# A change to a kernel

A Trainium2 kernel in raw Bass. Each change is traced through the code before it is run; then its result is given, and at the end why.

## The inputs

From the reference program:

~~~python
D_MODEL = 1024
BATCH = 1
SEQ = 256
DEPTH = 2
D_MIX = D_MODEL
MLA_HEADS = 8
NOPE_DIM = 64
ROPE_DIM = 32
V_DIM = 64
QK_DIM = NOPE_DIM + ROPE_DIM
Q_RANK = 256
KV_RANK = 128
MLA_WIDTH = MLA_HEADS * V_DIM
LRU_WIDTH = D_MIX - MLA_WIDTH
LRU_BLOCKS = 8
LRU_BLOCK = LRU_WIDTH // LRU_BLOCKS
CONV_WIDTH = 4
LRU_C = 8.0
IN_SPLITS = (Q_RANK, Q_RANK + KV_RANK, Q_RANK + KV_RANK + ROPE_DIM,
             Q_RANK + KV_RANK + ROPE_DIM + LRU_WIDTH)
IN_COLS = Q_RANK + KV_RANK + ROPE_DIM + 2 * LRU_WIDTH
D_FF = 2816
N_EXPERTS = 8
TOP_K = 2
D_FF_EXPERT = 3584
N_DENSE = (DEPTH + 1) // 2
N_MOE = DEPTH // 2
ROPE_THETA = 10000.0
Q_BLOCK = 128
EPS = 1e-6
kernel_name = "hymba_mla_rglru_moe_adaln_trunk"
~~~

The reference program's inputs, by name, type and shape:

~~~text
x: float32 [1, 256, 1024]
c: float32 [1, 1024]
positions: int32 [1, 256]
w_ada: float32 [2, 2, 1024, 3072]
b_ada: float32 [2, 2, 3072]
norm_gain: float32 [2, 2, 1024]
w_in: float32 [2, 1024, 1440]
latent_gain: float32 [2, 384]
w_q_up: float32 [2, 256, 768]
w_kv_up: float32 [2, 128, 1024]
q_gain: float32 [2, 96]
k_gain: float32 [2, 96]
conv_w: float32 [2, 4, 512]
conv_b: float32 [2, 512]
w_a: float32 [2, 8, 64, 64]
b_a: float32 [2, 512]
w_x: float32 [2, 8, 64, 64]
b_x: float32 [2, 512]
lru_lambda: float32 [2, 512]
out_gain: float32 [2, 1024]
w_out: float32 [2, 1024, 1024]
ffn_w_gate: float32 [1, 1024, 2816]
ffn_w_up: float32 [1, 1024, 2816]
ffn_w_down: float32 [1, 2816, 1024]
router_w: float32 [1, 1024, 8]
moe_w_gate: float32 [1, 8, 1024, 3584]
moe_w_up: float32 [1, 8, 1024, 3584]
moe_w_down: float32 [1, 8, 3584, 1024]
~~~

## The kernel

This version passes the check below. Parts that the changes do not touch are left out, as marked.

~~~python
from contextlib import ExitStack
import numpy as np
import concourse.bass as bass
from concourse import mybir
from concourse.alu_op_type import AluOpType as ALU
F32 = mybir.dt.float32
F32R = mybir.dt.float32r
I32 = mybir.dt.int32
U32 = mybir.dt.uint32
ACT = mybir.ActivationFunctionType
AX = mybir.AxisListType.X
P = 128
# ... lines 13 to 17 left out
EFT = 4
SLOTS = 7
SPLITS = 3
# ... lines 21 to 25 left out
def trunk(nc, x_in, c_in, pos_in, w_ada, b_ada, norm_gain, w_in, latent_gain, w_q_up, w_kv_up, q_gain, k_gain,
          conv_w, conv_b, w_a, b_a, w_x, b_x, lru_lambda, out_gain, w_out, ffn_gate, ffn_up, ffn_down,
          router_w, moe_gate, moe_up, moe_down, out):
    _, SEQ, D = x_in.shape
# ... lines 30 to 42 left out
    NE = router_w.shape[2]
    D_FFE = moe_gate.shape[3]
    LAT = Q_RANK + KV_RANK + ROPE
    NT = SEQ // P
    KD = D // P
# ... lines 48 to 50 left out
    EW = EFT * P
    ECHUNKS = D_FFE // EW
# ... lines 53 to 56 left out
    with ExitStack() as ctx:
        def sb(name, cols, dt=F32):
            return ctx.enter_context(nc.sbuf_tensor(name, [P, cols], dt))
# ... lines 60 to 64 left out
        def sem(name):
            if name not in sems:
                sems[name] = ctx.enter_context(nc.semaphore(name))
            return sems[name]
        ps = ctx.enter_context(nc.psum_tensor("ps", [P, 8, 512], F32))
        PIECE = KD * EW
        HALFP = PIECE // 2
        arena = sb("arena", SLOTS * PIECE)
        CELL = 3 * D
        CELLS = SLOTS * PIECE // CELL
        WORK0 = 3
        work = arena[:, WORK0 * CELL:CELLS * CELL]
        x = sb("x", NT * D)[:, :].rearrange("p (t d) -> p t d", t=NT)
        hT, hTr = (v[:, :].rearrange("p (k n) -> p k n", k=KD) for v in two_views("hT", KD * SEQ))
        F, Fr = two_views("F", 3724)
        ident = sb("ident", P)
        ones = sb("ones", P)
        zero = sb("zero", 2)
        iota = sb("iota", SEQ)
        colA = sb("colA", 126)
        colB = sb("colB", 96)
        adav = sb("adav", 4 * 24)[:, :].rearrange("p (a n) -> p a n", a=4)
        adaA = sb("adaA", 4 * KD)[:, :].rearrange("p (a n) -> p a n", a=4)
        cact = sb("cact", KD)
        hb = sb("hb", 16)
        m2ls = sb("m2ls", 2 * LT)
        st = sb("st", 48)
        rs = sb("rs", 48)
        mx = sb("mx", 2 * H)
        den = sb("den", 2 * H)
# ... lines 95 to 101 stand in the diff
        tokens, tokensr = two_views("tokens", 3 * D)
        def part(buf, at, *dims):
            n = int(np.prod(dims))
            v = buf[:, at:at + n]
            if len(dims) == 1:
                return v
            names = "abcd"[:len(dims)]
            return v.rearrange(f"p ({' '.join(names)}) -> p {' '.join(names)}",
                               **{k: d for k, d in zip(names[1:], dims[1:])})
        xn = part(F, 0, NT, D)
        gr = part(F, 0, LT, SEQ)
        cT = part(F, 1024, 3, SEQ)
        xp = part(F, 1792, LT, SEQ + TAPS - 1)
        mask = part(F, 2828, SEQ)
        gains = part(F, 3084, 4, QK)
        cs = part(F, 3468, NT, 2, HALF)
        rw = part(F, 3532, KD, NE)
        tri = part(F, 3596, P)
# ... lines 120 to 144 left out
        f_tg = part(F, 0, FT * SEQ)
        f_hid = part(F, FT * SEQ, FT * SEQ)
        hh = part(tokensr, 0, KD, SEQ)
        hl = hTr
        fh = part(tokensr, KD * SEQ, 2, FT * SEQ)
        fl = part(Fr, 2 * FT * SEQ, 2, FT * SEQ)
        hTh = part(tokensr, 0, KD, P)
        hTl = part(tokensr, KD * P, KD, P)
        fTh = part(tokensr, 2 * KD * P, EFT, P)
        fTl = part(tokensr, (2 * KD + EFT) * P, EFT, P)
        hnat = part(F, 0, NT, D)
        e_tg = part(F, 2048, EW)
        e_hid = part(F, 2560, EW)
        sel = part(F, 3072, NT, P)
        swT = part(F, 3328, NT * P)
        ynat = hT[:, 0:KD // 2, :].rearrange("p k n -> p (k n)")
        gate_cols = ynat.rearrange("p (k n) -> p k n", k=KD)
        gate_row = hT[:, KD // 2:KD, :].rearrange("p k n -> p (k n)")
        pos_i = sb("pos_i", NT, I32)
        pos_f = sb("pos_f", NT)
# ... lines 165 to 168 left out
        SPLIT0, TOKENS = CELLS, CELLS + 2 * SPLITS * HALFP // CELL
        def place(cell, cols):
            if cell < CELLS:
                return arena[:, cell * CELL:cell * CELL + cols]
            if cell < TOKENS:
                return split[:, (cell - SPLIT0) * CELL:(cell - SPLIT0) * CELL + cols]
# ... lines 175 to 178 left out
        units.append(("d", CHUNKS - 1))
        fills = [("ada", 0, k, c, []) for k, c in enumerate((0, 1, 2, 4, 5, 6, 7, 8))]
        fills += [("win", 0, i, SPLIT0 + i, []) for i in range(4)]
# ... lines 182 to 204 stand in the diff
            ("wout", 1, 1, 10, []),
            ("wout", 1, 2, 11, []),
        ]
        pieces = [("g", 0), ("u", 0)]
        for c in range(1, ECHUNKS):
            pieces += [("g", c), ("u", c), ("d", c - 1)]
        pieces.append(("d", ECHUNKS - 1))
        NP = len(pieces)
        HP = 2 * NP
        assert NP % SLOTS == 0 and HP % SPLITS == 0
        for i in range(SLOTS):
            fills.append(("moe", 0, i, None, {0: [("z_done", 2)], 2: [("rg_ps", 2)], 3: [("wout_done", 2)]}.get(i, [])))
        n_dma = {"ada": 1, "win": 1, "wout": 1, "small": 6}
        landed, total = {}, {}
        for kind, a, i, cell, _ in fills:
            if kind in n_dma:
                total[cell] = total.get(cell, 0) + 16 * n_dma[kind]
                landed[kind, a, i] = (cell, total[cell])
        def fill_sem(cell):
            return sem("small_in" if cell is None else f"place{cell}_in")
        def wait_fill(eng, kind, a, i):
            cell, value = landed[kind, a, i]
            eng.wait_ge(fill_sem(cell), value)
            return cell
# ... lines 229 to 248 stand in the diff
                at = piece_slot(i) * PIECE
                es = bass.ds(e, 1)
                if kind == "d":
                    src = moe_down[0, es, c * EW:(c + 1) * EW, :].rearrange("e (f p) n -> p (e f) n", p=P)
                    dst = part(arena, at, EFT, D)
                else:
                    w = moe_gate if kind == "g" else moe_up
# ... lines 256 to 262 stand in the diff
                    piece(i, 0)
                    continue
                if kind == "ffn":
                    f = slice(i * FW, (i + 1) * FW)
                    for u, src, dims in (("g", ffn_gate[0][:, f].rearrange("(k p) f -> p k f", p=P), (KD, FW)),
                                         ("u", ffn_up[0][:, f].rearrange("(k p) f -> p k f", p=P), (KD, FW)),
                                         ("d", ffn_down[0][f, :].rearrange("(f p) n -> p f n", p=P), (FT, D))):
                        sp.dma_start(part(unit(u, i), 0, *dims), src).then_inc(sem(f"ffn_{u}{i % 3}_in"), 16)
                    continue
                s = fill_sem(cell)
                if kind == "ada":
                    sp.dma_start(place(cell, 3 * D), w_ada[a // 2, a % 2, i * P:(i + 1) * P, :]).then_inc(s, 16)
                elif kind == "win":
                    sp.dma_start(part(place(cell, 2 * IN_COLS), 0, 2, IN_COLS),
                                 w_in[a, i * 2 * P:(i + 1) * 2 * P, :].rearrange("(k p) n -> p k n", p=P))\
                        .then_inc(s, 16)
                elif kind == "wout":
                    n = min(3, KD - 3 * i)
                    sp.dma_start(part(place(cell, n * D), 0, n, D),
                                 w_out[a, i * 3 * P:(i * 3 + n) * P, :].rearrange("(k p) n -> p k n", p=P))\
                        .then_inc(s, 16)
                else:
                    sp.dma_start(wq, w_q_up[a].rearrange("(k p) n -> p k n", p=P)).then_inc(s, 16)
                    sp.dma_start(wkv, w_kv_up[a]).then_inc(s, 16)
                    for g, w in enumerate((w_a, w_x)):
                        pair = w[a].rearrange("(i two) r c -> two r i c", two=2)
                        for two in range(2):
                            r = slice(64 * two, 64 * two + 64)
# ... lines 291 to 304 stand in the diff
        @block.gpsimd
        def _(pool):
            g = nc.gpsimd
            g.memset(ident[:, :], 0.0).then_inc(sem("g0"), 1)
            g.memset(ones[:, :], 1.0).then_inc(sem("g0"), 1)
            g.memset(zero[:, :], 0.0).then_inc(sem("g0"), 1)
            g.memset(tri, 1.0).then_inc(sem("g0"), 1)
            g.memset(mask, 0.0).then_inc(sem("g0"), 1)
            for i, f in enumerate(inv_freq):
                g.memset(ivf[:, i:i + 1], f).then_inc(sem("g0"), 1)
            pool.wait_ge(sem("g0"), 5 + HALF)
            g.affine_select(out=ident[:, :], in_=ident[:, :], compare_op=ALU.not_equal, fill=1.0, base=0,
# ... lines 317 to 321 left out
            g.iota(iota[:, :], pattern=[[1, SEQ]], base=0, channel_multiplier=0,
                   allow_small_or_imprecise_dtypes=True).then_inc(sem("consts"), 1)
            def ada(a):
                for k in range(KD):
                    w = place(wait_fill(pool, "ada", a, k), 3 * D)
                    n = (a - 1) * KD + k
                    if k == 0:
                        g.tensor_scalar(w, w, cact[:, 0:1], 0.0, ALU.mult, ALU.add).then_inc(sem("ada_step1"), 1)
                    else:
                        g.tensor_scalar(w, w, cact[:, k:k + 1], 0.0, ALU.mult, ALU.add).then_inc(sem("g_prod"), 1)
                        pool.wait_ge(sem("g_prod"), n - a + 1)
                        g.tensor_tensor(w, w, prev, ALU.add).then_inc(sem("ada_step1"), 1)
                    pool.wait_ge(sem("ada_step1"), n + 1)
# ... lines 335 to 354 left out
        def _(pe):
            mm = nc.tensor.matmul
            tr = nc.tensor.transpose
            def ada_reduce(a):
                if a == 0:
                    pe.wait_ge(sem("ada_step0"), KD)
                else:
                    pe.wait_ge(sem("ada_step1"), KD * a)
# ... lines 363 to 365 left out
                last.then_inc(sem("ada_red"), 1)
# ... lines 367 to 383 left out
            def mixer(l):
# ... lines 385 to 388 left out
                parts = [part(place(wait_fill(pe, "win", l, i), 2 * IN_COLS), 0, 2, IN_COLS) for i in range(4)]
                def win(k, a, b):
# ... lines 391 to 404 left out
                last.then_inc(sem("z_done"), 1)
# ... lines 406 to 482 left out
                parts = [part(place(wait_fill(pe, "wout", l, i), 3 * D), 0, 3, D) for i in range(3)]
# ... lines 484 to 488 left out
                last.then_inc(sem("wout_done"), 1)
# ... lines 490 to 493 left out
            def dense():
                norm_transposes(1)
                def triple(out_, w, xh, xl, first, last_):
                    h, lo = (s[:, w[0], w[1]:w[1] + P] for s in (wh, wl))
                    mm(out_, h, xh, start=first, stop=False, skip_group_check=True)
                    mm(out_, h, xl, start=False, stop=False, skip_group_check=True)
                    return mm(out_, lo, xh, start=False, stop=last_, skip_group_check=True)
# ... lines 501 to 525 left out
            def experts():
# ... lines 527 to 530 left out
                for t in range(NT):
                    for k in range(KD):
                        last = mm(ps[:, 4, t * NE:(t + 1) * NE], hT[:, k, t * P:(t + 1) * P], rw[:, k, :],
                                  start=(k == 0), stop=(k == KD - 1))
                last.then_inc(sem("lg_ps"), 1)
                for t in range(NT):
                    for j in range(KD):
                        last = tr(ps[:, 2 * t + j // 4, (j % 4) * P:(j % 4 + 1) * P], hT[:, j, t * P:(t + 1) * P],
                                  ident[:, :])
                last.then_inc(sem("hnat_ps"), 1)
                pe.wait_ge(sem("chosen"), 1)
                mm(ps[:, 5, 0:NE], tri, rs[:, 0:NE], start=True, stop=True)
                mm(ps[:, 5, NE:2 * NE], ones[:, :], rs[:, 0:NE], start=True, stop=False)
                mm(ps[:, 5, NE:2 * NE], tri, rs[:, NE:2 * NE], start=False, stop=True)
                mm(ps[:, 6, 0:NE], ones[:, :], rs[:, 0:NE], start=True, stop=False)
                mm(ps[:, 6, 0:NE], ones[:, :], rs[:, NE:2 * NE], start=False, stop=True).then_inc(sem("rank_ps"), 1)
                pe.wait_ge(sem("hnat"), 2)
                pe.wait_ge(sem("meta"), 1)
                pe.wait_ge(sem("gate_cols"), 1)
                for j in range(KD):
                    last = mm(ps[:, 6 + j // 4, (j % 4) * P:(j % 4 + 1) * P], gate_cols[:, j, :], ident[:, :],
# ... lines 552 to 578 stand in the diff
                    mm(out_, xh, h, start=first, stop=False, skip_group_check=True)
                    mm(out_, xh, lo, start=False, stop=False, skip_group_check=True)
                    return mm(out_, xl, h, start=False, stop=last_, skip_group_check=True)
                for j in range(HP):
                    kind, c = pieces[j // 2]
# ... lines 584 to 589 stand in the diff
                    if kind == "d":
                        for f in range(EFT // 2):
                            ff = half * EFT // 2 + f
                            for n in range(2):
                                last = triple(ps[:, 4 + n, :], fTh[:, ff, :], fTl[:, ff, :],
                                              (j % SPLITS, f * D + n * 512), 512, c == 0 and ff == 0,
                                              c == ECHUNKS - 1 and ff == EFT - 1)
                    else:
                        for k in range(KD // 2):
                            kk = half * KD // 2 + k
# ... lines 600 to 618 stand in the diff
            tr(ps[:, 0, 0:126], rowsA[0:126, :], ident[0:126, 0:126])
            tr(ps[:, 0, P:P + 96], rowsB[0:96, :], ident[0:96, 0:96]).then_inc(sem("cols_ps"), 1)
            pe.wait_ge(sem("cols_in"), 1)
# ... lines 622 to 628 left out
        def _(act):
            A = nc.scalar.activation
            r = rowsA
            s = sem("rowsA_in")
# ... lines 633 to 648 left out
            A(cact[:, :], colA[:, C0:C0 + KD], ACT.Tanh, scale=0.5).then_inc(sem("a_set"), 1)
            A(m2ls[:, :], colA[:, LM:LM + 8], ACT.Abs).then_inc(sem("a_set"), 1)
            act.wait_ge(sem("a_set"), 2)
            A(m2ls[:, :], m2ls[:, :], ACT.Exp, scale=-1.0).then_inc(sem("a_set"), 1)
            act.wait_ge(sem("ang"), 1)
            A(cs.rearrange("p t i n -> p i t n"), ang, ACT.Sin).then_inc(sem("cs"), 1)
            roots = [0]
            def root(n):
                roots[0] += 1
                act.wait_ge(sem("ms"), roots[0])
                A(rs[:, 0:n], st[:, 0:n], ACT.Sqrt).then_inc(sem("root"), 1)
            def norm(n, meanwhile=None):
# ... lines 661 to 664 left out
                for t in range(NT):
                    A(xn[:, t, :], x[:, t, :], ACT.Square, accum_out=st[:, t:t + 1]).then_inc(sem("ss_n"), 1)
# ... lines 667 to 680 left out
            def mixer(l):
# ... lines 682 to 690 left out
                A(xp[:, :, TAPS - 1:], bank2(6).rearrange("p (i n) -> p i n", i=LT), ACT.Copy).then_inc(sem("xp"), 1)
                act.wait_ge(sem("rec_ps"), 2 * l + 2)
                A(gr, bank2(0).rearrange("p (i n) -> p i n", i=LT), ACT.Copy).then_inc(sem("rec_sb"), 1)
                act.wait_ge(sem("rec_sb"), l + 1)
                A(lq, gr, ACT.Square).then_inc(sem("g_sq"), 1)
# ... lines 696 to 716 left out
                A(lq, lq, ACT.Tanh, scale=GELU_B).then_inc(sem("g_tanh"), 1)
# ... lines 718 to 741 left out
                A(PT[:, 1, :, :].rearrange("p h n -> p (h n)"), bank2(2), ACT.Copy).then_inc(sem("pT_a"), 1)
                act.wait_ge(sem("pT_ps"), 2 * l + 2)
                A(PT[:, 0, :, :].rearrange("p h n -> p (h n)"), bank2(0), ACT.Copy).then_inc(sem("pT_a"), 1)
                act.wait_ge(sem("lq_free"), l + 1)
                A(lq, la, ACT.Sqrt).then_inc(sem("lroot"), 1)
                act.wait_ge(sem("rec"), l + 1)
                A(la, lx, ACT.Square).then_inc(sem("recsq"), 1)
                act.wait_ge(sem("o_sb"), l + 1)
                for t in range(NT):
                    last = A(PT[:, t, 0:H // 2, :].rearrange("p h n -> p (h n)"),
# ... lines 752 to 756 left out
                A(rbc, rbc, ACT.Sqrt).then_inc(sem("rbc_root"), 1)
                act.wait_ge(sem("onT_ps"), l + 1)
                for i in range(2):
                    last = A(mT[:, i, :], ps[:, 0, i * SEQ:(i + 1) * SEQ], ACT.Copy,
                             scale=colA[:, OG + 8 * l + i:OG + 8 * l + i + 1])
                last.then_inc(sem("mT_a"), 1)
                act.wait_ge(sem("wout_done"), l + 1)
                gate_evac(2 * l)
            def dense():
                def high(n):
                    kind, c = units[n]
# ... lines 768 to 778 stand in the diff
                        .then_inc(sem("hh"), 1)
                for n, (kind, c) in enumerate(units):
                    if kind == "u":
                        act.wait_ge(sem("f_wused"), n + 1)
                        A(f_tg, ps[:, 2 * (c % 2), :], ACT.Tanh, scale=0.5).then_inc(sem("f_tanh"), 1)
                        act.wait_ge(sem("f_hid"), c + 1)
                        A(fh[:, c % 2, :], f_hid, ACT.Copy).then_inc(sem("fh"), 1)
                    if n + SPLITS < len(units):
                        high(n + SPLITS)
                act.wait_ge(sem("f_wused"), len(units))
                gate_evac(1)
            def experts():
                norm(3)
                act.wait_ge(sem("hnat_ps"), 1)
                A(hnat[:, 0, :], bank2(0), ACT.Copy).then_inc(sem("hnat"), 1)
# ... lines 794 to 818 stand in the diff
                        A(e_tg, ps[:, 2 * (c % 2), :], ACT.Tanh, scale=0.5).then_inc(sem("e_tanh"), 1)
                    if j in turn_after:
# ... lines 821 to 828 stand in the diff
                    dense()
                else:
                    experts()
        @block.vector
        def _(dve):
            v = nc.vector
            chain = [0]
            def link(ins):
                chain[0] += 1
                ins.then_inc(sem("dve"), 1)
                dve.wait_ge(sem("dve"), chain[0])
# ... lines 840 to 855 left out
            for i in range(KD):
                w = place(wait_fill(dve, "ada", 0, i), 3 * D)
# ... lines 858 to 901 left out
            def norm(n, meanwhile=None):
# ... lines 903 to 909 left out
                for a in ((0,), (1,), (2, 3), ())[n]:
                    dve.wait_ge(sem("ada_red"), a + 1)
# ... lines 912 to 948 left out
            def mixer(l):
# ... lines 950 to 1047 left out
                v.tensor_copy(PT[:, 2, :, :].rearrange("p h n -> p (h n)"), bank2(4)).then_inc(sem("pT_d"), 1)
# ... lines 1049 to 1083 left out
                dve.wait_ge(sem("mT_a"), l + 1)
                v.tensor_copy(mark[:, 9:10], cact[:, 0:1]).then_inc(sem("mT"), 1)
                dve.wait_ge(sem("wout_done"), l + 1)
                residual(2 * l)
# ... lines 1088 to 1093 stand in the diff
                dve.wait_ge(sem("hT_dve"), 2)
                for half in range(2):
                    hs = slice(4 * half, 4 * half + 4)
                    dve.wait_ge(sem("hh"), half + 1)
                    v.tensor_tensor(hl[:, hs, :], hT[:, hs, :], hh[:, hs, :].bitcast(F32), ALU.subtract)\
                        .then_inc(sem("hl"), 1)
                low(1)
                low(2)
                for n, (kind, c) in enumerate(units):
                    if kind == "u":
# ... lines 1104 to 1110 left out
                        v.tensor_tensor(fl[:, c % 2, :], f_hid, fh[:, c % 2, :].bitcast(F32), ALU.subtract)\
# ... lines 1112 to 1116 left out
            def experts():
# ... lines 1118 to 1138 left out
                v.tensor_copy(hnat[:, 1, :], bank2(2)).then_inc(sem("hnat"), 1)
# ... lines 1140 to 1143 left out
                for t in range(NT):
                    one = part(F, 2584 + 64 * t, 2, 8)
                    link(v.tensor_scalar(one[:, 1, :], one[:, 1, :], st[:, 8 + t:9 + t], None, ALU.mult))
                    link(v.scalar_tensor_tensor(out=wts[:, t, :], in0=one[:, 0, :], scalar=st[:, 10 + t:11 + t],
                                                in1=one[:, 1, :], op0=ALU.mult, op1=ALU.add))
                dve.wait_ge(sem("rank_ps"), 1)
                pm = posm.rearrange("p t e -> p (t e)")
                link(v.scalar_tensor_tensor(out=pm, in0=ps[:, 5, 0:NT * NE], scalar=1.0, in1=rs[:, 0:NT * NE],
                                            op0=ALU.add, op1=ALU.mult))
                link(v.tensor_scalar(pm, pm, -1.0, None, ALU.add))
                cnt = part(F, 2700, NE)
                tmp = part(F, 2708, NE)
                inc = part(F, 2716, NE)
                per = part(F, 2724, NE)
                link(v.tensor_copy(cnt, ps[:, 6, 0:NE]))
# ... lines 1159 to 1217 stand in the diff
                        b = 2 * (c % 2)
                        v.scalar_tensor_tensor(out=e_tg, in0=e_tg, scalar=1.0, in1=ps[:, b, :], op0=ALU.add,
                                               op1=ALU.mult).then_inc(sem("e_mid"), 1)
                        dve.wait_ge(sem("e_mid"), p * ECHUNKS + c + 1)
                        v.scalar_tensor_tensor(out=e_hid, in0=e_tg, scalar=0.5, in1=ps[:, b + 1, :], op0=ALU.mult,
                                               op1=ALU.mult).then_inc(sem("e_hid"), 1)
                    if j in turn_after:
                        c = turn_after[j]
                        dve.wait_ge(sem("fT_hi"), p * ECHUNKS + c + 1)
# ... lines 1227 to 1242 stand in the diff
                    dense()
                else:
                    experts()
# ... lines 1246 to 1248 left out
def kernel(**inputs):
# ... lines 1250 to 1253 left out
    for name in _INS:
        a = np.ascontiguousarray(inputs[name])
        arrays[f"in_{name}"] = a
        args.append(nc.dram_tensor(f"in_{name}", a.shape, mybir.dt.from_np(a.dtype), kind="ExternalInput").ap())
    shape = arrays["in_x"].shape
    args.append(nc.dram_tensor("out_x", shape, F32, kind="ExternalOutput").ap())
# ... lines 1260 to 1262 left out
~~~

## The check

Each version is built for the chip and then run in the instruction-level simulator with its race detector on. The run must end, and the outputs must be finite and agree with the reference within bounds. A version can fail by a data race, a semaphore race, a deadlock, NaN or inf, wrong values, a read of memory that it has not written, or a refusal by the build. The simulator fills memory that was never written with NaN and refuses most reads of bytes that still belong to an earlier tile.

## Change 1, to the kernel above

~~~diff
--- before.py
+++ after.py
@@ -95,7 +95,7 @@
         mark = sb("mark", 16)
         posm = sb("posm", NT * NE)[:, :].rearrange("p (t e) -> p t e", t=NT)
         wts = sb("wts", NT * NE)[:, :].rearrange("p (t e) -> p t e", t=NT)
-        meta = sb("meta", 2 * 2 * NE + 1, I32)
+        meta = sb("meta", 2 * (2 * NE + 1) + 1, I32)
         split, splitr = two_views("split", 2 * SPLITS * HALFP)
         wh = splitr[:, 0:SPLITS * HALFP].rearrange("p (s n) -> p s n", s=SPLITS)
         wl = splitr[:, SPLITS * HALFP:].rearrange("p (s n) -> p s n", s=SPLITS)
@@ -182,23 +182,23 @@
         fills += [("small", 0, 0, None, [("wbd_zero", 1)])]
         fills += [("ada", 1, k, c, w) for k, (c, w) in enumerate((
             (TOKENS, []), (0, [("ada_step0", 2)]), (1, [("ada_step0", 3)]), (2, [("ada_step0", 4)]),
-            (TOKENS, [("ada_step1", 2)]), (0, [("ada_step1", 3)]), (9, [("z_done", 1)]), (12, [("z_done", 1)])))]
-        fills += [("wout", 0, 0, 1, [("ada_step1", 4)]), ("wout", 0, 1, 2, [("ada_step1", 5)]),
-                  ("wout", 0, 2, 0, [("ada_step1", 7)])]
-        ada2 = [("ada", 2, k, c, w) for k, (c, w) in enumerate((
-            (11, [("z_done", 1)]), (10, [("z_done", 1)]), (TOKENS, [("ada_step1", 6)]), (0, [("wout_done", 1)]),
-            (1, [("ada_red", 2)]), (2, [("wout_done", 1)]), (0, [("ada_step1", 13)]), (1, [("ada_step1", 14)])))]
-        ada3 = [("ada", 3, k, (2, 0)[k % 2], [("ada_step1", 15 + k if k < 2 else 16 + k)]) for k in range(KD)]
+            (0, [("ada_step1", 3)]), (1, [("ada_step1", 4)]), (2, [("ada_step1", 5)]), (0, [("ada_step1", 6)])))]
+        fills += [("wout", 0, i, SPLIT0 + i, [("z_done", 1)]) for i in range(3)]
+        fills += [("ada", 2, k, c, w) for k, (c, w) in enumerate((
+            (1, [("ada_step1", 7)]), (2, [("ada_step1", 8)]), (12, []), (1, [("ada_step1", 10)]),
+            (2, [("ada_step1", 11)]), (12, [("ada_step1", 12)]), (1, [("ada_step1", 13)]), (2, [("ada_step1", 14)])))]
+        ada3 = [("ada", 3, k, (1, 0)[k % 2], [("ada_step1", 16) if k == 0 else ("ada_red", 2) if k == 1 else
+                                              ("ada_step1", 16 + k)]) for k in range(KD)]
         ffn = [("ffn", 0, c, WORK0 + 2 * (c % 3),
                 [("f_lo", units.index(("d", c - 3)) + 1) if c >= 3 else ("wout_done", 1)]) for c in range(CHUNKS)]
-        fills += ada2[:3] + [ffn[0], ada2[3], ffn[1], ada2[4], ada2[5], ffn[2], ada2[6], ada2[7]]
+        fills += ffn[:3]
         for c in range(3, CHUNKS):
             fills += [ffn[c], ada3[c - 3]]
         assert CHUNKS - 3 == KD
         fills += [
-            ("win", 1, 0, 2, [("ada_step1", 24)]),
+            ("win", 1, 0, 1, [("ada_step1", 24)]),
             ("win", 1, 1, 6, [("f_lo", 3 * CHUNKS)]),
-            ("win", 1, 2, 1, [("ada_red", 3)]),
+            ("win", 1, 2, 2, [("ada_red", 3)]),
             ("win", 1, 3, 0, [("ada_red", 4)]),
             ("small", 1, 0, None, [("wbd_zero", 2)]),
             ("wout", 1, 0, 9, [("f_wused", 3 * CHUNKS)]),
@@ -229,20 +229,25 @@
         def unit(kind, c):
             at = (WORK0 + 2 * (c % 3)) * CELL + "gud".index(kind) * HALFP
             return arena[:, at:at + HALFP]
+        TABLE = 2 * NE + 1
+        COUNT = 2 * TABLE
         def piece_slot(i):
             return i % SLOTS
         def piece_half(j):
+            j = j % HP
             at = piece_slot(j // 2) * PIECE + (j % 2) * HALFP
             return arena[:, at:at + HALFP]
         def bank2(b, n=2):
             return ps[:, b:b + n, :].rearrange("p b n -> p (b n)")
         up_done = {c: 2 * pieces.index(("u", c)) + 1 for c in range(ECHUNKS)}
-        turn_after = {up_done[c] + 2: c for c in range(ECHUNKS)}
+        turn_after = {up_done[c] + (2 if c < ECHUNKS - 1 else 1): c for c in range(ECHUNKS)}
+        GATHER_AFTER = up_done[ECHUNKS - 1]
+        SWT_AFTER = SPLIT_H_AFTER = GATHER_AFTER + 2
+        assert (ECHUNKS - 1) % 2 == 0
         silu_after = {j: c for c, j in up_done.items()}
         block = ctx.enter_context(nc.Block())
         @block.sync
         def _(sp):
-            sp.wait_ge(sem("rowsA_in"), 16 * 9)
             sp.dma_start(x[:, :, :], x_in[0].rearrange("(t p) d -> p t d", p=P)).then_inc(sem("x_in"), 16)
             def piece(i, e):
                 kind, c = pieces[i]
@@ -256,7 +261,9 @@
                     src = w[0, es, :, c * EW:(c + 1) * EW].rearrange("e (k p) f -> p (e k) f", p=P)
                     dst = part(arena, at, KD, EW)
                 sp.dma_start(dst, src).then_inc(sem(f"piece{piece_slot(i)}_in"), 16)
-            for kind, a, i, cell, waits in fills:
+            for n, (kind, a, i, cell, waits) in enumerate(fills):
+                if n == 1:
+                    sp.wait_ge(sem("rowsA_in"), 16 * 9)
                 for name, value in waits:
                     sp.wait_ge(sem(name), value)
                 if kind == "moe":
@@ -291,14 +298,19 @@
                             sp.dma_start(wbd[r, g, :, r], pair[two]).then_inc(s, 16)
             def rest(p, e, n0, n1):
                 for i in range(n0, n1):
-                    sp.wait_ge(sem("w_lo"), p * HP + 2 * (i - SLOTS) + 2)
+                    n = i + (pieces[min(i + 1, NP - 1)] == ("d", 0))
+                    if pieces[i] != ("d", 0):
+                        sp.wait_ge(sem("w_lo"), p * HP + 2 * (n - SLOTS) + 2)
                     piece(i, e)
             rest(0, 0, SLOTS, NP)
             sp.wait_ge(sem("meta"), 1)
-            passes = sp.value_load(meta[0:1, 4 * NE:4 * NE + 1], min_val=NE, max_val=2 * NE)
+            passes = sp.value_load(meta[0:1, COUNT:COUNT + 1], min_val=NE, max_val=2 * NE)
+            AHEAD = (SPLITS + 1) // 2
+            rest(1, sp.value_load(meta[0:1, 1:2], min_val=0, max_val=NE - 1), 0, AHEAD)
             with sp.Fori(1, passes) as p:
-                e = sp.value_load(meta[0:1, bass.ds(p, 1)], min_val=0, max_val=NE - 1)
-                rest(p, e, 0, NP)
+                e, e_next = (sp.value_load(meta[0:1, bass.ds(q, 1)], min_val=0, max_val=NE - 1) for q in (p, p + 1))
+                rest(p, e, AHEAD, NP)
+                rest(p + 1, e_next, 0, AHEAD)
             sp.wait_ge(sem("x_final"), 1)
             sp.dma_start(out[0].rearrange("(t p) d -> p t d", p=P), x[:, :, :]).then_inc(sem("out"), 16)
             sp.wait_ge(sem("out"), 16)
@@ -552,27 +564,41 @@
                               start=True, stop=True)
                 last.then_inc(sem("gate_ps"), 1)
                 pe.wait_ge(sem("gate_row"), 1)
-                for i in range(SPLITS + 1):
-                    mm(ps[:, 7, 0:1], ident[:, :], zero[:, 0:1], start=True, stop=True)\
-                        .then_inc(sem("w_used" if i else "spread_ps"), 1)
-                passes = pe.value_load(meta[0:1, 4 * NE:4 * NE + 1], min_val=NE, max_val=2 * NE)
+                for i in range(SPLITS):
+                    mm(ps[:, 7, 0:1], ident[:, :], zero[:, 0:1], start=True, stop=True).then_inc(sem("w_used"), 1)
+                gather(0)
+                weights(0)
+                passes = pe.value_load(meta[0:1, COUNT:COUNT + 1], min_val=NE, max_val=2 * NE)
                 with pe.Fori(0, passes) as p:
                     one_pass(p)
-            def one_pass(p):
-                pe.wait_ge(sem("x_add"), p + 1)
+                spread(passes, 0)
+                spread(passes, 1)
+            def gather(p):
                 pe.wait_ge(sem("sel"), 2 * p + 1)
-                mm(ps[:, 6, 0:1], ident[:, :], zero[:, 0:1], start=True, stop=True)
+                mm(ps[:, 2, 0:1], ident[:, :], zero[:, 0:1], start=True, stop=True)
                 for k in range(KD):
                     for t in range(NT):
-                        last = mm(ps[:, k // 4, (k % 4) * P:(k % 4 + 1) * P], hnat[:, t, k * P:(k + 1) * P],
+                        last = mm(ps[:, 2 + k // 4, (k % 4) * P:(k % 4 + 1) * P], hnat[:, t, k * P:(k + 1) * P],
                                   sel[:, t, :], start=(t == 0), stop=(t == NT - 1))
                     if k % 4 == 3:
                         last.then_inc(sem("gath_ps"), 1)
+            def weights(p):
                 pe.wait_ge(sem("sel"), 2 * p + 2)
                 mm(ps[:, 7, 0:1], ident[:, :], zero[:, 0:1], start=True, stop=True)
                 for t in range(NT):
-                    last = tr(ps[:, 6, t * P:(t + 1) * P], sel[:, t, :], ident[:, :])
+                    last = tr(ps[:, 7, t * P:(t + 1) * P], sel[:, t, :], ident[:, :])
                 last.then_inc(sem("swT_ps"), 1)
+            def spread(p, t):
+                pe.wait_ge(sem("y_sb"), p + 1)
+                if t == 0:
+                    pe.wait_ge(sem("hT_lo"), 2 * p + 2)
+                pe.wait_ge(sem("x_add"), 2 * p + t + 1)
+                mm(ps[:, 2, 0:1], ident[:, :], zero[:, 0:1], start=True, stop=True)
+                for half in range(2):
+                    last = mm(ps[:, 2 + half, :], swT[:, t * P:(t + 1) * P], ynat[:, half * 512:(half + 1) * 512],
+                              start=True, stop=True)
+                last.then_inc(sem("spread_ps"), 1)
+            def one_pass(p):
                 def triple(out_, xh, xl, at, n, first, last_):
                     b, c0 = at
                     h, lo = wh[:, b, c0:c0 + n], wl[:, b, c0:c0 + n]
@@ -584,6 +610,8 @@
                     half = j % 2
                     if kind == "g" and c == 0:
                         pe.wait_ge(sem("hT_lo"), 2 * p + half + 1)
+                    if kind == "g" and c == 1 and half == 0:
+                        pe.wait_ge(sem("x_add"), 2 * p + 3)
                     if kind == "d" and half == 0:
                         pe.wait_ge(sem("fT_lo"), p * ECHUNKS + c + 1)
                     pe.wait_ge(sem("w_lo"), p * HP + j + 1)
@@ -600,19 +628,20 @@
                             last = triple(ps[:, 2 * (c % 2) + (kind == "u"), :], hTh[:, kk, :], hTl[:, kk, :],
                                           (j % SPLITS, k * EW), EW, kk == 0, kk == KD - 1)
                     last.then_inc(sem("w_used"), 1)
+                    if j in (0, 2):
+                        spread(p, j // 2)
+                    if j == GATHER_AFTER:
+                        gather(p + 1)
                     if j in turn_after:
                         c = turn_after[j]
                         pe.wait_ge(sem("e_hid"), p * ECHUNKS + c + 1)
+                        if c == 1:
+                            pe.wait_ge(sem("swT"), p + 1)
                         for f in range(EFT):
                             last = tr(ps[:, 6 + c % 2, f * P:(f + 1) * P], e_hid[:, f * P:(f + 1) * P], ident[:, :])
                         last.then_inc(sem("fT_ps"), 1)
-                pe.wait_ge(sem("swT"), p + 1)
-                pe.wait_ge(sem("y_sb"), p + 1)
-                for i in range(4):
-                    t, half = i // 2, i % 2
-                    last = mm(ps[:, i, :], swT[:, t * P:(t + 1) * P], ynat[:, half * 512:(half + 1) * 512],
-                              start=True, stop=True)
-                    last.then_inc(sem("spread_ps"), 1)
+                    if j == SWT_AFTER:
+                        weights(p + 1)
             pe.wait_ge(sem("consts"), 1)
             pe.wait_ge(sem("rowsA_in"), 16 * 9)
             pe.wait_ge(sem("rowsB_in"), 16)
@@ -768,11 +797,8 @@
                     act.wait_ge(sem(f"ffn_{kind}{c % 3}_in"), 16 * (c // 3 + 1))
                     if n >= SPLITS:
                         act.wait_ge(sem("f_wused"), n - SPLITS + 1)
-                    else:
-                        act.wait_ge(sem("ada_step1"), 11)
                     A(wh[:, n % SPLITS, :], unit(kind, c), ACT.Copy).then_inc(sem("f_hi"), 1)
                 norm(1, lambda: [high(n) for n in range(SPLITS)])
-                act.wait_ge(sem("ada_step1"), 12)
                 for half, ready in enumerate(("hT_act", "hT_dve")):
                     act.wait_ge(sem(ready), 2)
                     A(hh[:, 4 * half:4 * half + 4, :], hT[:, 4 * half:4 * half + 4, :], ACT.Copy)\
@@ -794,25 +820,29 @@
                 act.wait_ge(sem("w_dif"), 1)
                 A(st[:, 8:10], st[:, 8:10], ACT.Exp).then_inc(sem("w_exp"), 1)
                 act.wait_ge(sem("meta"), 1)
-                passes = act.value_load(meta[0:1, 4 * NE:4 * NE + 1], min_val=NE, max_val=2 * NE)
+                passes = act.value_load(meta[0:1, COUNT:COUNT + 1], min_val=NE, max_val=2 * NE)
+                for j in range(SPLITS):
+                    high(0, j)
+                high_h(0)
                 with act.Fori(0, passes) as p:
                     one_pass(p)
-            def one_pass(p):
-                def high(j):
-                    i = j // 2
-                    act.wait_ge(sem(f"piece{piece_slot(i)}_in"), 16 * (NP // SLOTS * p + i // SLOTS + 1))
-                    act.wait_ge(sem("w_used"), p * HP + j + 1)
-                    A(wh[:, j % SPLITS, :], piece_half(j), ACT.Copy).then_inc(sem("w_hi"), 1)
-                high(0)
-                high(1)
+            def high(p, j):
+                i = j // 2
+                n = NP // SLOTS * p + i // SLOTS + 1
+                act.wait_ge(sem(f"piece{piece_slot(i)}_in"), 16 * n)
+                act.wait_ge(sem("w_used"), p * HP + j + 1)
+                A(wh[:, j % SPLITS, :], piece_half(j), ACT.Copy).then_inc(sem("w_hi"), 1)
+            def high_h(p):
                 for half in range(2):
                     act.wait_ge(sem("gath_ps"), 2 * p + half + 1)
-                    A(hTh[:, half * 4:half * 4 + 4, :].rearrange("p k n -> p (k n)"), ps[:, half, :], ACT.Copy)\
+                    A(hTh[:, half * 4:half * 4 + 4, :].rearrange("p k n -> p (k n)"), ps[:, 2 + half, :], ACT.Copy)\
                         .then_inc(sem("hT_hi"), 1)
-                act.wait_ge(sem("swT_ps"), p + 1)
-                A(swT, ps[:, 6, 0:NT * P], ACT.Copy).then_inc(sem("swT"), 1)
-                high(2)
+            def one_pass(p):
                 for j in range(HP):
+                    if j == 3:
+                        act.wait_ge(sem("spread_ps"), 2 * p + 2)
+                        act.wait_ge(sem("swT_ps"), p + 1)
+                        A(swT, ps[:, 7, 0:NT * P], ACT.Copy).then_inc(sem("swT"), 1)
                     if j in silu_after:
                         c = silu_after[j]
                         act.wait_ge(sem("w_used"), p * HP + j + 1 + SPLITS)
@@ -821,8 +851,9 @@
                         act.wait_ge(sem("fT_ps"), p * ECHUNKS + turn_after[j] + 1)
                         A(fTh.rearrange("p k n -> p (k n)"), ps[:, 6 + turn_after[j] % 2, :], ACT.Copy)\
                             .then_inc(sem("fT_hi"), 1)
-                    if j + SPLITS < HP:
-                        high(j + SPLITS)
+                    if j == SPLIT_H_AFTER:
+                        high_h(p + 1)
+                    high(p, j + SPLITS)
             for l in range(DEPTH):
                 mixer(l)
                 if l == 0:
@@ -1088,6 +1119,8 @@
             def dense():
                 def low(n):
                     dve.wait_ge(sem("f_hi"), n + 1)
+                    if n in (1, 2):
+                        dve.wait_ge(sem("ada_step1"), 15)
                     v.tensor_tensor(wl[:, n % SPLITS, :], unit(*units[n]), wh[:, n % SPLITS, :].bitcast(F32),
                                     ALU.subtract).then_inc(sem("f_lo"), 1)
                 norm(1, lambda: low(0))
@@ -1159,59 +1192,76 @@
                 link(v.tensor_scalar(per, cnt, float(P), 1.0, ALU.is_gt, ALU.add))
                 link(v.tensor_scalar(tmp, per, 0.0, 1.0, ALU.mult, ALU.add))
                 link(v.tensor_tensor_scan(inc, tmp, per, 0.0, ALU.mult, ALU.add))
-                link(v.tensor_copy(meta[:, 4 * NE:], inc[:, NE - 1:NE]))
+                link(v.tensor_copy(meta[:, COUNT:], inc[:, NE - 1:NE]))
                 link(v.tensor_tensor(inc, inc, per, ALU.subtract))
-                started = part(F, 2740, 2 * NE, NE)
-                starts = part(F, 2900, 2 * NE, NE)
-                pass_of = iota[:, 0:2 * NE].unsqueeze(2).broadcast_to([P, 2 * NE, NE])
-                link(v.tensor_tensor(started, inc.unsqueeze(1).broadcast_to([P, 2 * NE, NE]), pass_of, ALU.is_le))
-                link(v.tensor_tensor(starts, started, inc.unsqueeze(1).broadcast_to([P, 2 * NE, NE]), ALU.mult))
-                expert_of = part(F, 3040, 2 * NE)
-                first_of = part(F, 3056, 2 * NE)
+                started = part(F, 2732, TABLE, NE)
+                starts = part(F, 2872, TABLE, NE)
+                pass_of = iota[:, 0:TABLE].unsqueeze(2).broadcast_to([P, TABLE, NE])
+                link(v.tensor_tensor(started, inc.unsqueeze(1).broadcast_to([P, TABLE, NE]), pass_of, ALU.is_le))
+                link(v.tensor_tensor(starts, started, inc.unsqueeze(1).broadcast_to([P, TABLE, NE]), ALU.mult))
+                expert_of = part(F, 3012, TABLE)
+                first_of = part(F, 3032, TABLE)
                 link(v.tensor_reduce(expert_of, started, AX, ALU.add))
                 link(v.tensor_reduce(first_of, starts, AX, ALU.max))
                 link(v.tensor_scalar(expert_of, expert_of, -1.0, None, ALU.add))
-                link(v.tensor_tensor(first_of, iota[:, 0:2 * NE], first_of, ALU.subtract))
+                link(v.tensor_tensor(first_of, iota[:, 0:TABLE], first_of, ALU.subtract))
                 link(v.tensor_scalar(first_of, first_of, 1.0, None, ALU.min))
-                link(v.tensor_copy(meta[:, 0:2 * NE], expert_of))
-                link(v.tensor_copy(meta[:, 2 * NE:4 * NE], first_of))
+                link(v.tensor_copy(meta[:, 0:TABLE], expert_of))
+                link(v.tensor_copy(meta[:, TABLE:COUNT], first_of))
                 v.tensor_copy(mark[:, 14:15], cact[:, 0:1]).then_inc(sem("meta"), 1)
                 for j in range(KD):
                     last = v.tensor_scalar(gate_cols[:, j, :], ones[:, :], adav[:, 3, 16 + j:17 + j], None, ALU.mult)
                 last.then_inc(sem("gate_cols"), 1)
                 dve.wait_ge(sem("gate_ps"), 1)
                 v.tensor_copy(gate_row, bank2(6)).then_inc(sem("gate_row"), 1)
+                v.memset(swT, 0.0)
+                v.memset(ynat, 0.0).then_inc(sem("y_sb"), 1)
                 v.tensor_copy(mark[:, 2:3], cact[:, 0:1]).then_inc(sem("x_add"), 1)
-                passes = dve.value_load(meta[0:1, 4 * NE:4 * NE + 1], min_val=NE, max_val=2 * NE)
+                select(0)
+                low(0, 0)
+                low_h(0)
+                low(0, 1)
+                low(0, 2)
+                passes = dve.value_load(meta[0:1, COUNT:COUNT + 1], min_val=NE, max_val=2 * NE)
                 with dve.Fori(0, passes) as p:
-                    e = dve.value_load(meta[0:1, bass.ds(p, 1)], min_val=0, max_val=NE - 1)
-                    second = dve.value_load(meta[0:1, bass.ds(p + 2 * NE, 1)], min_val=0, max_val=1)
-                    one_pass(p, e, second)
-                dve.wait_ge(sem("x_add"), passes + 1)
+                    one_pass(p)
+                add(passes, 0)
+                add(passes, 1)
+                dve.wait_ge(sem("x_add"), 2 * passes + 3)
                 v.tensor_copy(mark[:, 15:16], cact[:, 0:1]).then_inc(sem("x_final"), 1)
-            def one_pass(p, e, second):
-                def low(j):
-                    dve.wait_ge(sem("w_hi"), p * HP + j + 1)
-                    v.tensor_tensor(wl[:, j % SPLITS, :], piece_half(j), wh[:, j % SPLITS, :].bitcast(F32),
-                                    ALU.subtract).then_inc(sem("w_lo"), 1)
-                slots = iota[:, bass.ds(second * P, P)]
-                dve.wait_ge(sem("spread_ps"), 4 * p + 1)
-                for t in range(NT):
-                    last = v.tensor_scalar(sel[:, t, :], slots, posm[:, t, bass.ds(e, 1)], None, ALU.is_equal)
-                last.then_inc(sem("sel"), 1)
-                low(0)
+            def low(p, j):
+                dve.wait_ge(sem("w_hi"), p * HP + j + 1)
+                v.tensor_tensor(wl[:, j % SPLITS, :], piece_half(j), wh[:, j % SPLITS, :].bitcast(F32),
+                                ALU.subtract).then_inc(sem("w_lo"), 1)
+            def low_h(p):
                 for half in range(2):
                     dve.wait_ge(sem("hT_hi"), 2 * p + half + 1)
-                    v.tensor_tensor(hTl[:, half * 4:half * 4 + 4, :].rearrange("p k n -> p (k n)"), ps[:, half, :],
+                    v.tensor_tensor(hTl[:, half * 4:half * 4 + 4, :].rearrange("p k n -> p (k n)"),
+                                    ps[:, 2 + half, :],
                                     hTh[:, half * 4:half * 4 + 4, :].rearrange("p k n -> p (k n)").bitcast(F32),
                                     ALU.subtract).then_inc(sem("hT_lo"), 1)
-                for t in range(NT):
-                    last = v.tensor_scalar(sel[:, t, :], slots, posm[:, t, bass.ds(e, 1)],
-                                           wts[:, t, bass.ds(e, 1)], ALU.is_equal, ALU.mult)
-                last.then_inc(sem("sel"), 1)
-                low(1)
-                low(2)
+            def select(p, weigh=(False, True)):
+                e = dve.value_load(meta[0:1, bass.ds(p, 1)], min_val=0, max_val=NE - 1)
+                second = dve.value_load(meta[0:1, bass.ds(p + TABLE, 1)], min_val=0, max_val=1)
+                slots = iota[:, bass.ds(second * P, P)]
+                for weighted in weigh:
+                    if weighted:
+                        dve.wait_ge(sem("gath_ps"), 2 * p + 2)
+                    for t in range(NT):
+                        place_ = posm[:, t, bass.ds(e, 1)]
+                        last = v.tensor_scalar(sel[:, t, :], slots, place_, wts[:, t, bass.ds(e, 1)] if weighted
+                                               else None, ALU.is_equal, *((ALU.mult,) if weighted else ()))
+                    last.then_inc(sem("sel"), 1)
+            def add(p, t):
+                dve.wait_ge(sem("spread_ps"), 2 * p + t + 1)
+                v.tensor_tensor(x[:, t, :], x[:, t, :], bank2(2), ALU.add).then_inc(sem("x_add"), 1)
+            def one_pass(p):
                 for j in range(HP):
+                    if j in (0, 2):
+                        add(p, j // 2)
+                    if j == 10:
+                        dve.wait_ge(sem("swT_ps"), p + 1)
+                        select(p + 1, (False,))
                     if j in silu_after:
                         c = silu_after[j]
                         dve.wait_ge(sem("e_tanh"), p * ECHUNKS + c + 1)
@@ -1227,16 +1277,14 @@
                         v.tensor_tensor(fTl.rearrange("p k n -> p (k n)"), ps[:, 6 + c % 2, :],
                                         fTh.rearrange("p k n -> p (k n)").bitcast(F32), ALU.subtract)\
                             .then_inc(sem("fT_lo"), 1)
-                    if j + SPLITS < HP:
-                        low(j + SPLITS)
-                dve.wait_ge(sem("w_used"), (p + 1) * HP + SPLITS)
-                v.tensor_tensor(ynat, bank2(4), gate_row, ALU.mult).then_inc(sem("y_sb"), 1)
-                for i in range(4):
-                    t, half = i // 2, i % 2
-                    dve.wait_ge(sem("spread_ps"), 4 * p + 2 + i)
-                    xs = x[:, t, half * 512:(half + 1) * 512]
-                    last = v.tensor_tensor(xs, xs, ps[:, i, :], ALU.add)
-                last.then_inc(sem("x_add"), 1)
+                    if j == GATHER_AFTER + 1:
+                        select(p + 1, (True,))
+                    if j == SPLIT_H_AFTER:
+                        low_h(p + 1)
+                    if j == HP - 1:
+                        dve.wait_ge(sem("w_used"), (p + 1) * HP + SPLITS)
+                        v.tensor_tensor(ynat, bank2(4), gate_row, ALU.mult).then_inc(sem("y_sb"), 1)
+                    low(p, j + SPLITS)
             for l in range(DEPTH):
                 mixer(l)
                 if l == 0:
~~~

### Trace

1. The hunks in order.
- `meta` grows from 33 to 35 int32 columns (8 bytes a partition).
- The fills move wout 0 to cells 9..11, and ada 1, 2 and 3 to cells 0, 1, 2 and 12.
- `TABLE`, `COUNT`, `piece_half` modulo HP, `turn_after`, `GATHER_AFTER` and `SWT_AFTER` are defined. The SP rowsA wait moves after the first fill, and `rest` fetches two pieces ahead.
- PE: gather goes to banks 2 and 3, `weights` to bank 7, and `spread` is deferred into the next pass.
- ACT: dense loses its two `ada_step1` waits, and `high`/`high_h` are pulled out of the pass.
- DVE: `low` in dense waits `ada_step1` 15; the tables have 17 entries; `select`, `add` and `low_h` are split up.

2. Constants. ECHUNKS = 3584/512 = 7. The pieces are g0 u0 g1 u1 d0 g2 u2 d1 ... g6 u6 d5 d6, so NP = 21 and HP = 42. u6 is piece 18 (halves 36, 37), d5 is piece 19 (38, 39), d6 is piece 20 (40, 41). `up_done` = 3, 7, 13, 19, 25, 31, 37. The new `turn_after` keys are 5, 9, 15, 21, 27, 33 and 38. GATHER_AFTER = 37 and SWT_AFTER = 39.

3. Fill cells. CELL is 3072 and the arena holds cells 0..8; cells 9..12 are in split, and 13 is tokens. A cell used at ada step n with k below 7 is free once step n+1 is done, at `ada_step1` n+2; the cell of k=7 is free only after its `ada_reduce`. ada 1 k=1 in cell 0 (n=1) is free at 3, and k=4 waits 3. ada 2 k=0 goes to cell 1, last used at n=5, and waits 7. k=2 goes to cell 12, which held win 0 part 3; SP has already passed `("z_done", 1)` for wout 0. k=3, cell 1, n=8, waits 10. ada 3 k=0, cell 1, last n=14, waits 16; k=1, cell 0, waits `ada_red` 2. win 1 waits 24, `ada_red` 3 and `ada_red` 4. All agree.

4. Could dense splits overwrite a live cell? wh covers cells 9 and 10, which now hold wout 0; ACT passes `wout_done` in the mixer. wl slots 1 and 2 reach into cell 12, whose last ada 2 use is n=13, free at 15. `dve.wait_ge(sem("ada_step1"), 15)` closes that. tokens now holds only ada 1 k=0. DVE's norm(1) waits `ada_red` 2, behind step 8; the path from there to ACT's hh write runs partly through left-out lines.

5. SP prefetch. Piece 0 of pass 1 waits `w_lo` 42-14+2 = 30, that is half 29, the end of piece 14 in slot 0. Piece 3 uses n=4 and waits p*42-4, which covers pieces 17 and 18; d0 may then skip its wait. `high` for half 42 asks slot 0 for 3p+4 arrivals, the first piece of pass p+1. meta index p+1 is at most 16, inside 17 entries.

6. Tables in F: `started` is 2732..2868, `starts` 2872..3008, `expert_of` 3012..3029, `first_of` 3032..3049. `per` ends at 2732 and sel begins at 3072, so nothing overlaps.

7. Spread and add. `x_add` starts at 1. spread(0,0) waits 1, add(0,0) makes 2, spread(0,1) waits 2, add(0,1) makes 3, and g1 (j=4; chunk 1 uses banks 2 and 3) waits 3. The final wait 2*passes+3 is met by the two trailing adds. For pass 0, swT and ynat are zeroed by DVE before `y_sb` 1, and `gate_ps` frees the gate_cols bytes. The trailing spread(passes) waits `hT_lo` 2*passes+2, supplied by the last `low_h(p + 1)`.

8. sel. The values are 1 and 2 before the loop; pass 0 adds 3 at j=10 (after `swT_ps` 1) and 4 at j=38 (after `gath_ps` 4). gather(1) waits 3 and weights(1) waits 4. Counts match, and each rewrite of sel follows its reader.

9. Banks at the pass end. gather(p+1) after j=37 writes banks 2 and 3, last used by chunk 5; PE passed `e_hid` for c=5 at j=33. weights at j=39 writes bank 7; chunk 5's transposes there were read before `fT_lo` 6, awaited at j=38. hTh is rewritten only after `gath_ps`, which follows u6's last matmul.

10. fTh at the new turn. It is one buffer of EFT = 4 blocks for every chunk. Is chunk c-1 finished with it when chunk c is turned? For c=1 the turn follows j=9, and d0 is halves 8 and 9: finished. For c=5 the turn follows j=33, and d4 is 32 and 33: finished. For c=6 the turn now follows j=38, while d5 is 38 and 39: one half remains.

11. Follow it in pass 0. PE at j=38 waits `fT_lo` 6 and multiplies with fTh blocks 0 and 1. It then waits `e_hid` 7, transposes into bank 6 and increments `fT_ps` to 7. At j=39 it waits only `w_lo` 40, then reads `fTh[:, ff, :]` and `fTl[:, ff, :]` for ff = 2 and 3, chunk 5's data.
ACT at j=38 runs `act.wait_ge(sem("fT_ps"), p * ECHUNKS + turn_after[j] + 1)`, value 7, then `A(fTh..., ps[:, 6 + ...], ACT.Copy)` over all four blocks.

12. Could another wait order ACT's write after j=39's reads? The previous ACT wait is in `high(p, 40)`, `w_used` 41, which with the three initial increments means half 37. `high(p, 41)`, waiting for half 38, comes after the fTh write, and half 39's completion is awaited later still. In the other direction, `w_lo` 40 comes from `low(p, 39)` at DVE j=36, before the new fTh exists. So neither side waits for the other. DVE's fTl write after `fT_hi` 7 is likewise unordered with PE's reads at j=39. The Trainium skill describes engines as synchronizing only through semaphores, so nothing else supplies the order.

13. Does anything stop the run earlier? At j=38 the chain is gather, `e_hid` 7, `fT_ps`, `fT_hi`, the weighted select, `low(p, 41)`; each producer precedes its consumer, so no cycle appears. The SBUF growth is 8 bytes.

14. Weighing. The one fault found is that ACT's fTh copy and DVE's fTl subtract for chunk 6 share bytes with d5's second half on PE, with no semaphore between them, in every pass from the first. Wrong sums could follow, but the race detector should meet the unordered accesses first. The forecast is a data race.

Verdict before the run: it fails with a data race (chance of passing: 4 in 100).

### Result

The version failed with a data race.

~~~text
RaceCondition: Single-core race (core 0)
WRITE(tokens_r) without proper synchronization with prior op READ(tokens_r) which is PE instruction #2944, but this WRITE is only synchronized with PE instructions through #2939.
Prior Instruction I-3869 :  PE Matmult out=[dt.float32@ps_set+2560:[[4096, 128], [1, 512]]] in=[dt.float32r@split_r_set+6656:[[12288, 128], [1, 512]], dt.float32r@tokens_r_set+2304:[[3072, 128], [1, 128]]] start_tensor_calc=False stop_tensor_calc=False tile_size=(128, 128) tile_position=(0, 0) 
Current Instruction I-4647 : ACT Activation wait:S[fT_ps]>=R[Activation_tmp_4644] out=[dt.float32r@tokens_r_set+2048:[[3072, 128], [1, 512]]] in=[dt.float32@ps_set+3072:[[4096, 128], [1, 512]], 0, 1, 0] func=ActivationFunctionType.Copy  update:S[fT_hi]++1
  Fil
~~~

## Trying a fix

Steps 10 to 12 found this fault: `tokens_r+2304` is `fTh` block 2, read by d5's half 39 (PE #2944, into bank 5). ACT I-4647, synchronized through #2939 via `fT_ps`, overwrites `fTh`. Chunk 6's key must return to 39, which also orders `fTl`.

~~~diff
--- before.py
+++ after.py
@@ -241,5 +241,5 @@
             return ps[:, b:b + n, :].rearrange("p b n -> p (b n)")
         up_done = {c: 2 * pieces.index(("u", c)) + 1 for c in range(ECHUNKS)}
-        turn_after = {up_done[c] + (2 if c < ECHUNKS - 1 else 1): c for c in range(ECHUNKS)}
+        turn_after = {up_done[c] + 2: c for c in range(ECHUNKS)}
         GATHER_AFTER = up_done[ECHUNKS - 1]
         SWT_AFTER = SPLIT_H_AFTER = GATHER_AFTER + 2
~~~

At key 39 PE increments `fT_ps` to 7 only after d5's second half, so the `fTh` copy and the `fTl` subtract follow its reads. `weights(p + 1)` then waits for the select at DVE j=38, which needs only `gath_ps`; no cycle appears, and no count or space changes. The remaining risk is a fault at the pass boundary or in the trailing spreads, which the run had not reached. Chance of passing: 88 in 100.

The patched version passed the check.

The pass bears out the restored key: one line gives all seven turns the same distance, and the trailing spreads now ran through the check; the patched version was not run on a chip. It cures the fault for `fTh` and `fTl` alike by PE's order, with no added wait. It gives up one part of the change: chunk 6's transposes no longer come before d5's second half on PE, and their splitting no longer runs beside it. Returning the key was one way, not the only one: a wait in ACT for half 39 before the `fTh` copy would order both writes too (not run).

## Why change 1 failed

The deciding rule is the message's own: a write must be synchronized with the prior read of the same bytes. Before the change, key 39 put chunk 6's transposes behind d5's second half on PE, so the `fT_ps` that ACT awaits came after those reads. A chip would be exposed too (not run): the Trainium skill's overview calls unsynced concurrent access to the same memory a real hazard.

The trace in hindsight. The forecast of the trace was right, and by the real cause. Step 10 found the pair by laying key 38 against halves 38 and 39; steps 11 and 12 decided it. Step 4 leans partly on left-out lines for the order of `ada_red` before the hh write. Step 6's "nothing overlaps" is false as written: its four tables lie inside `e_hid`, which is columns 2560 to 3071 of F. That does no harm, since DVE writes `e_hid` only after its own last read of the tables, which `link` has waited for. The later pass shows no simulator error in the fill cells, spread counts and banks of steps 3 to 9, which the patched version leaves as they were. The DVE write to `fTl` that step 12 also names is absent from the message; the patched version orders it through the same signal, since it waits for `fT_hi`.

To carry over. When a change signals a producer earlier in another engine's instruction order, list the reads of the destination's bytes that now come after that signal, and find the wait or the engine order that puts the overwrite behind them.
